# A change to a kernel

A Trainium2 kernel in raw Bass. Each change is traced through the code before it is run; then its result is given, and at the end why.

## The inputs

From the reference program:

~~~python
D_MODEL = 2048
BATCH = 1
SEQ = 256
DEPTH = 2
N_META = 16
HEAD_DIM = 64
SSM_WIDTH = D_MODEL // 2
SSM_GROUP = 16
SSM_GROUPS = SSM_WIDTH // SSM_GROUP
SSM_STATE = 64
FOX_WIDTH = D_MODEL // 4
FOX_HEADS = FOX_WIDTH // HEAD_DIM
DSA_WIDTH = D_MODEL - SSM_WIDTH - FOX_WIDTH
DSA_HEADS = DSA_WIDTH // HEAD_DIM
KV_RANK = D_MODEL // 16
IDX_HEADS = 16
IDX_DIM = 64
TOPK_MAX = 256
ROPE_THETA = 500000.0
ROT_DIM = HEAD_DIM // 4
D_FF = 11 * D_MODEL // 4
CONV_WIDTH = 3
Q_BLOCK = 128
LN_EPS = 1e-5
RMS_EPS = 1e-6
NEG_INF = -1e30
DT_MIN = 0.001
DT_MAX = 0.1
ALPHA = (2.0 * DEPTH) ** 0.25
BETA = (8.0 * DEPTH) ** -0.25
IN_SPLITS = (SSM_WIDTH, FOX_WIDTH, FOX_WIDTH, FOX_WIDTH, FOX_HEADS, DSA_WIDTH, KV_RANK,
             IDX_HEADS * IDX_DIM, IDX_DIM, IDX_HEADS)
IN_WIDTH = sum(IN_SPLITS)
SPLIT_POINTS = tuple(int(s) for s in np.cumsum(IN_SPLITS)[:-1])
GROUP_SPLIT_POINTS = (SSM_WIDTH, SSM_WIDTH + FOX_WIDTH)
kernel_name = 'hybrid_s5_fox_dsa_trunk'
~~~

The reference program's inputs, by name, type and shape:

~~~text
x: float32 [1, 256, 2048]
meta_tokens: float32 [16, 2048]
ln_in_g: float32 [2048]
ln_in_b: float32 [2048]
w_in: float32 [2, 2048, 4312]
ssm_lam_re: float32 [2, 64, 64]
ssm_lam_im: float32 [2, 64, 64]
ssm_log_dt: float32 [2, 64]
ssm_b_re: float32 [2, 64, 64, 16]
ssm_b_im: float32 [2, 64, 64, 16]
ssm_c_re: float32 [2, 64, 16, 64]
ssm_c_im: float32 [2, 64, 16, 64]
ssm_d: float32 [2, 1024]
ssm_glu_w: float32 [2, 1024, 1024]
ssm_glu_b: float32 [2, 1024]
fox_f_bias: float32 [2, 8]
kv_norm_g: float32 [2, 128]
w_kv_up: float32 [2, 128, 1024]
mix_norm_g: float32 [2, 2048]
w_out: float32 [2, 2048, 2048]
ln1_g: float32 [2, 2048]
ln1_b: float32 [2, 2048]
w_up: float32 [2, 2048, 11264]
conv_w: float32 [2, 3, 11264]
conv_b: float32 [2, 11264]
w_down: float32 [2, 5632, 2048]
ln2_g: float32 [2, 2048]
ln2_b: float32 [2, 2048]
~~~

## The kernel

This version passes the check below. Parts that the changes do not touch are left out, as marked.

~~~python
from contextlib import ExitStack
import concourse.bass as bass
import numpy as np
from concourse import mybir
F32 = mybir.dt.float32
F32R = mybir.dt.float32r
ALU = mybir.AluOpType
ACT = mybir.ActivationFunctionType
AX_X = mybir.AxisListType.X
P = 128
D_MODEL, SEQ, N_META, DEPTH = 2048, 256, 16, 2
NT = SEQ + N_META
HEAD = 64
SSM_W, GROUP, STATE = D_MODEL // 2, 16, 64
HEADS = 8
KV_RANK = 128
IDX_HEADS = 16
TOPK = min(256, SEQ // 4)
D_FF = 11 * D_MODEL // 4
ALPHA = (2.0 * DEPTH) ** 0.25
# ... lines 21 to 25 left out
TWO_PI_LOW = 6.283185
ROUND = 12582912.0
DT = D_MODEL // P
FT = D_FF // P
UT = SSM_W // P
ST = SSM_W // GROUP * STATE // P
MASK_T = 96
QT = [(s, min(MASK_T, NT - s)) for s in range(0, NT, MASK_T)]
NQ = len(QT)
KB = 4
SLOTS = 4
PHASES = {"in": (15, DT // KB, 1), "glu": (4, UT // KB, 4), "late": (2, DT // KB, 2), "gated": (8, UT // KB, 4),
          "fox": (8, 1, 1), "out": (8, 1, 8), "up": (FT, DT // KB, 2), "down": (8, FT // KB, 8)}
SPLIT = ("in", "late", "gated", "fox", "out", "up", "down")
RAMP = (8, 5)
BLOCKS_PER_LAYER = sum(g * b for g, b, _ in PHASES.values())
GROUPS_PER_LAYER = sum(g for p, (g, _, _) in PHASES.items() if p != "in")
SPLIT_PER_LAYER = sum(PHASES[p][0] * PHASES[p][1] for p in SPLIT)
def first_block(layer, phase):
    names = list(PHASES)
    return layer * BLOCKS_PER_LAYER + sum(PHASES[n][0] * PHASES[n][1] for n in names[:names.index(phase)])
def first_group(layer, phase):
    names = list(PHASES)[1:]
    return layer * GROUPS_PER_LAYER + sum(PHASES[n][0] for n in names[:names.index(phase)])
def first_split(layer, phase):
    return layer * SPLIT_PER_LAYER + sum(PHASES[n][0] * PHASES[n][1] for n in SPLIT[:SPLIT.index(phase)])
def first_low(layer, phase):
    mine = ("in",) if phase == "in" else ("late", "gated", "fox", "out", "up", "down")
# ... lines 54 to 60 stand in the diff
BLOCKS_IN = 2 * TILES_IN
WIDE = 4
WOVEN = 2 * WIDE
FIRST_BLOCKS = [0, 4, 1, 5, 2, 3, 6, 7]
AHEAD = 5
IN_ORDER = [(t, b) for b in range(2) for t in range(WIDE)] + [(t, b) for t in range(WIDE, TILES_IN) for b in range(2)]
STEPS = 2 * UT + 1
def blocks_at(step, pos):
    n = AHEAD + 7 * (step // 2) + 4 * (step % 2) + pos
    return [n] if n < BLOCKS_IN and not (step % 2 and pos == 3) else []
def tiles_before(step):
    n = AHEAD + 7 * (step // 2) + 4 * (step % 2)
    return sum(b for _, b in IN_ORDER[0:max(n, 0)])
ROPE_STEPS = {6: (0,), 7: (1, 2), 8: (3, 4), 9: (5, 6), 10: (7, 8), 13: (9,), 14: (10,), 15: (11, 12)}
ROPES = 17
LATE_ROPES = {9: 13, 10: 14, 17: 15, 18: 16}
MS_STEP = 6
KV_STEPS = {11: (0, 1), 12: (2, 3), 13: (4, 5), 14: (6, 7)}
GATE_STEP, FORMS_STEP, CUM_STEP = 8, 11, 12
SIDE = ([("rope", 0), ("ms", 0)] + [("rope", r) for r in range(1, 9)] + [("kv", t) for t in range(4)] +
        [("rope", 9), ("kv", 4), ("kv", 5), ("rope", 10), ("kv", 6), ("kv", 7), ("rope", 11), ("rope", 12)])
GELU_PARTS = {STEPS - 2: (0, UT // 2), STEPS - 1: (UT // 2, UT - 1)}
def side_bank(kind, n):
    return 2 + SIDE.index((kind, n)) % 2
CHUNKS = DT // 2
PIVOT = 4
EARLY = 6
NORM_PARTS = 1 + (DT - EARLY) // 2
SQ_DOWN = 12
SQ_PLACE = {3: 6, 4: 8, 5: 10, 6: 2, 7: 6}
LAST_T0 = (N_META - 2, N_META)
UNITS = 2 * HEADS * NQ
def unit(n):
    kind, i = n // (HEADS * NQ), n % (HEADS * NQ)
    return kind, 2 * (i // (2 * NQ)) + i % 2, i % (2 * NQ) // 2
def index_unit(n):
    return 2 * (n // (2 * NQ)) + n % 2, n % (2 * NQ) // 2
S_BANKS = (4, 5, 3)
V_BANKS = (4, 5, 7, 0, 1, 3)
Y_BANKS = (2, 2, 2, 4, 5, 6)
GATE_NORM = 3
GATED_FROM = 16
FOX_NORM = UNITS // 2 + 3
DRAIN_PARTS = {UNITS: range(0, 2), UNITS + 1: range(2, 3), UNITS + 2: range(3, 4)}
def out_banks(phase, g):
    if phase == "fox" and g == 0:
        return slice(2, 5, 2)
    first = 2 * ((g + (phase in ("fox", "out"))) % 2)
    return slice(first, first + 2, 1)
# ... lines 110 to 116 stand in the diff
PARAM = {}
_at = 0
for _name, _cols in (("lam_re", DEPTH * ST), ("lam_im", DEPTH * ST), ("log_dt", DEPTH * ST), ("powers", PW), ("ln_in_g", DT), ("ln_in_b", DT), ("ln1_g", DEPTH * DT), ("ln1_b", DEPTH * DT),
                     ("ln2_g", DEPTH * DT), ("ln2_b", DEPTH * DT), ("mix_g", DEPTH * DT),
                     ("conv", DEPTH * FT * 8), ("glu_b", DEPTH * UT),
                     ("d_skip", DEPTH * UT), ("kv_g", DEPTH), ("f_bias", DEPTH)):
    PARAM[_name] = (_at, _cols)
    _at += _cols
PARAM_COLS = _at
DECAY_COLS = PARAM["ln_in_g"][0]
def hybrid_trunk(nc, x, stream, consts, params, ssm_b, ssm_c, w_kv, out):
    with ExitStack() as ctx:
        def sem(name):
            return ctx.enter_context(nc.semaphore(name))
        base = (nc.sbuf_base + 63) // 64 * 64
        cursor = {"at": base}
        def place(name, shape, dt=F32, at=None):
            size = 4 * int(np.prod(shape[1:]))
            where = cursor["at"] if at is None else at
            t = nc.alloc_sbuf_tensor_at(name, shape, dt, offset=where)
            if at is None:
                cursor["at"] += (size + 31) // 32 * 32
            return t, where + (size + 31) // 32 * 32
        h, _ = place("h", [P, DT, NT])
        x_lo, _ = place("x_lo", [P, DT, NT], F32R, at=base)
        raw, _ = place("raw", [P, SLOTS, KB, 2 * P])
        w_hi, _ = place("w_hi", [P, SLOTS, KB, 2 * P], F32R)
        par, _ = place("par", [P, PARAM_COLS])
        ones, _ = place("ones_p", [P, P])
        rstd, _ = place("rstd", [P, NT])
        low = cursor["at"]
        x_hi, e = place("x_hi", [P, DT, NT], F32R, at=low)
        high = e
        g_both, ffn_end = place("g_both", [P, 2, FT, NT], F32R, at=high)
# ... lines 151 to 158 left out
        pivot, _ = place("pivot", [P, NT], at=e2)
        assert e <= nc.sbuf_usable_end, (e, nc.sbuf_usable_end)
        end = nc.sbuf_usable_end
        sq_first, e = place("sq_first", [P, DT, NT], at=high)
        first_pivot, _ = place("first_pivot", [P, NT], at=e)
# ... lines 164 to 167 left out
        proj, e = place("proj", [P, 36, NT], at=high)
        kv, e = place("kv", [P, 8, NT], at=e)
        y_lo = [place("gated_lo", [P, UT, NT], F32R, at=e)[0], place("attended_lo", [P, UT, NT], F32R, at=high)[0]]
        in_lo = [place("in_lo_a", [P, SLOTS // 2, KB, 2 * P], F32R, at=e)[0]]
        yssm, e = place("yssm", [P, UT, NT], at=e)
        gated_w = [place(f"gated_w{b}", [P, KB, 2 * P], F32R, at=a)[0] for b, a in enumerate(
            (high + 4 * NT * IQ0, high + 4 * NT * IQ0 + 4 * KB * 2 * P, high + 4 * NT * FV0, e))]
        wkv, e = place("wkv", [P, 1024], at=e)
        cst, e = place("cst", [P, CONST_COLS], at=e)
        ident_r, e = place("ident_r", [P, MASK_T], F32R, at=e)
        causal_r, e = place("causal_r", [P, MASK_T], F32R, at=e)
        sel_r, e = place("sel_r", [P, 2 * HEADS], F32R, at=e)
        mixer_end = e
        sq_out, _ = place("sq_out", [P, DT, NT], at=mixer_end)
        v_tok, e = place("v_tok", [P, 2, NQ, 512], at=mixer_end)
        y_tok, e = place("y_tok", [P, 2, NQ, 512], at=e)
        gate_sq, _ = place("gate_sq", [P, UT, NT], at=e - UT * NT * 4)
        work, e2 = place("work", [P, 2, NQ, NT], at=e)
        probs, e2 = place("probs", [P, 3, NT], at=e2)
        pt, e2 = place("pt", [P, 2, NQ, MASK_T], at=e2)
        relu, e2 = place("relu", [P, 4, NT], at=e2)
        dsa_bias, e = place("dsa_bias", [P, NQ, NT], F32R, at=e2)
        top8, e = place("top8", [P, NQ, 8], at=e)
        iw_tok, e = place("iw_tok", [P, NQ, 32], at=e)
        stat, e = place("stat", [P, 5, 8], at=e)
        attention_end = e
        y_at = (end - DT * NT * 4) // 32 * 32
        assert e <= y_at and w_lo_end <= y_at
        y_hi, e = place("y_hi", [P, DT, NT], F32R, at=y_at)
        b_st, e = place("b_st", [P, UT, 2, 4, GROUP], at=mixer_end)
        c_st, e = place("c_st", [P, UT, 2, 4, GROUP], at=e)
        abp, e = place("abp", [P, CH, 2, 4, 2 * GROUP], at=e)
        cap, e = place("cap", [P, 2, 2, 4, PW, 2 * GROUP], at=e)
        kexp, e = place("kexp", [P, CH, 4, 2 * GROUP], at=e)
        more_lo, e = place("in_lo_b", [P, SLOTS // 2, KB, 2 * P], F32R, at=e)
        in_lo.append(more_lo)
        abt, e = place("abt", [P, CH, 2, P], at=e)
# ... lines 205 to 211 stand in the diff
        side, e = place("side", [P, 2, NT], at=max(e, y_at + UT * NT * 4))
        cum, e = place("cum", [P, NT], F32R, at=e)
        a_re, e = place("a_re", [P, UT, 2, 4, PW], at=max(e, sq_down_end))
        a_im, e = place("a_im", [P, UT, 2, 4, PW], at=e)
        angle, e = place("angle", [P, ST, PW], at=e)
        mag, e = place("mag", [P, ST, PW], at=e)
        z_re, e = place("z_re", [P, ST], at=e)
        z_im, e = place("z_im", [P, ST], at=e)
        assert e <= end, (e, end)
        ps = ctx.enter_context(nc.psum_tensor("ps", [P, 8, 512], F32))
        def const(name, rows=P, cols=None):
            at, n = CONST[name]
            return cst[0:rows, at:at + (cols or n)]
        def rope_tile(r):
            if r < 9:
                return proj[:, IQ0 + r - 1 if r else IK, :]
            return kv[:, r - 9, :] if r < 13 else proj[:, DQ0 + r - 13, :]
        def squares_of(n):
            return (sq_down if n % 2 == 0 else sq_out) if n else sq_first
        def square_at(n, g):
            return SQ_PLACE[g] if n % 2 == 0 else 2 * g
        def squared_by(n, part):
            return 4 + NORM_PARTS * (n - 1) + part + 1
        def group_done(n, g):
            return first_group((n - 1) // 2, "out" if n % 2 else "down") + g + 3
        def w_low(phase, slot):
            if phase == "in":
# ... lines 239 to 242 left out
        def param(name, at, n=1, rows=P):
            o = PARAM[name][0] + at
            return par[0:rows, o:o + n]
# ... lines 246 to 258 left out
        turns_made, table_made, abs_made, zeroed = (sem(n) for n in ("turns_made", "table_made", "abs_made", "zeroed"))
        abp_made, abt_mm, abt_made, cap_made, k_mm, kexp_made, skip_made = (sem(n) for n in (
            "abp_made", "abt_mm", "abt_made", "cap_made", "k_mm", "kexp_made", "skip_made"))
        p_made, p_read, s_made, y_mm, y_read = (sem(n) for n in ("p_made", "p_read", "s_made", "y_mm", "y_read"))
# ... lines 263 to 282 left out
        def _(sp):
# ... lines 284 to 290 left out
            for l in range(DEPTH):
                mixer, gates, ffn = (first_block(l, p) + SLOTS for p in ("in", "glu", "late"))
                end_at = min(first_block(l + 1, "in") + SLOTS, DEPTH * BLOCKS_PER_LAYER)
                for first, last, free, count in ((mixer, gates, in_lo_made, first_low(l, "in")),
                                                 (gates, ffn, block_used, gates - SLOTS),
                                                 (ffn, end_at, lo_made, first_low(l, "late"))):
                    with sp.Fori(0, (last - first) // SLOTS) as it:
                        for b in range(SLOTS):
                            src = stream[bass.ds(it * SLOTS + (first + b), 1), :, :].rearrange("a p (k m) -> p (a k) m", k=KB)
                            sp.wait_ge(free, it * SLOTS + (count + b + 1))
                            sp.dma_start(raw[:, b, :, :], src).then_inc(w_loaded[b], 16)
            for c in range(4):
                sp.wait_ge(h_made, CHUNKS * 2 * DEPTH + 2 * (c + 1))
                sp.dma_start(out[:, 4 * c:4 * c + 4, :], h[:, 4 * c:4 * c + 4, :]).then_inc(stored, 16)
            sp.wait_ge(stored, 64)
        @block.gpsimd
        def _(pool):
            nc.gpsimd.memset(ones[:, :], 1.0).then_inc(ones_made, 1)
            for l in range(DEPTH):
                if l:
                    pool.wait_ge(mean_made, 2 * l + 1)
                else:
                    pool.wait_ge(par_loaded, 16)
                pool.dma_start(cst[:, :], consts).then_inc(mix_loaded, 16)
                pool.dma_start(wkv[:, :], w_kv[l]).then_inc(mix_loaded, 16)
                pool.dma_start(b_st[:, :, :, :, :], ssm_b[l]).then_inc(mix_loaded, 16)
                pool.dma_start(c_st[:, :, :, :, :], ssm_c[l]).then_inc(mix_loaded, 16)
                nc.gpsimd.memset(abp[:, :, :, :, :], 0.0).then_inc(zeroed, 1)
                nc.gpsimd.memset(cap[:, :, :, :, :, :], 0.0).then_inc(zeroed, 1)
# ... lines 320 to 326 stand in the diff
                return LAST_T0[0] if l == DEPTH - 1 else 0
            def products(l, phase, rhs, ready, t0=0, wide=None):
                groups, blocks, body = PHASES[phase]
                b0, g0 = first_block(l, phase), first_group(l, phase)
                s0 = first_low(l, phase)
                with ExitStack() as loop:
                    it = loop.enter_context(pe.Fori(1, groups // body)) if groups > body else 0
                    for g in range(body):
                        pe.wait_ge(psum_free, it * body + g0 + g + 1)
                        for b in range(blocks):
                            n = g * blocks + b
                            slot = (b0 + n) % SLOTS
                            pe.wait_ge(lo_made, it * (body * blocks) + (s0 + n + 1))
                            banks = out_banks(phase, g)
                            if wide:
                                wide_block(phase, slot, b, banks.start, blocks * KB, wide, ready if g == 0 else None, t0)
                            else:
                                split_block(phase, slot, b, banks, blocks * KB, rhs, ready if ready and g == 0 else None, t0)
                        if phase != "up" and g == 2:
                            pe.wait_ge(h_summed, 2 * (2 * l + (phase == "down")) + 2)
                            for k in range(2):
                                mm = pe.matmul(ps[:, 4, 0:NT], ones[:, :], hsum[:, k, :], start=k == 0, stop=k == 1)
                            mm.then_inc(pivot_made, 1)
            def split_block(phase, slot, b, banks, tiles, rhs, ready=None, t0=0, part=range(KB)):
                lo_w = w_low(phase, slot)
                for kk in part:
                    k = b * KB + kk
                    if ready and k % 2 == 0:
# ... lines 355 to 415 left out
            def layer_norm_sums(n):
                last = [(h, DT - 2), (h, DT - 1)]
                folded = [(hsum, 0), (hsum, 1)]
                for i, (part, k) in enumerate(last + folded if n % 2 else folded + last):
                    if k == DT - 2:
                        pe.wait_ge(psum_free, group_done(n, 7))
                    elif k == 0:
                        pe.wait_ge(mean_summed, n)
                    mm = pe.matmul(ps[:, 5, 0:NT], ones[:, :], part[:, k, :], start=i == 0, stop=i == 3)
                mm.then_inc(mean_made, 1)
                last = square_at(n, 7)
                for i, k in enumerate((last, last + 1, 0, 1)):
                    if i == 0:
                        pe.wait_ge(squared, squared_by(n, NORM_PARTS - 1))
                    elif i == 2:
                        pe.wait_ge(sq_summed, n + 1)
                    mm = pe.matmul(ps[:, 6, 0:NT], ones[:, :], squares_of(n)[:, k, :], start=i == 0, stop=i == 3)
                mm.then_inc(var_made, 1)
            def decay_transposes(l, m):
                pe.wait_ge(abp_made, l * UT + m + 1)
                if l * UT + m:
                    pe.wait_ge(p_read, l * UT + m)
                for i in range(2 * CH):
                    mm = pe.transpose(ps[:, 4 + i // 4, i % 4 * P:i % 4 * P + P],
                                      abp[:, i // 2, i % 2, :, :].rearrange("p e q -> p (e q)"), const("ident"))
                mm.then_inc(abt_mm, 1)
            def chunk_kernel(l, m):
                pe.wait_ge(cap_made, l * UT + m + 1)
# ... lines 444 to 450 stand in the diff
                pe.wait_ge(abt_made, l * UT + m + 1)
                if m:
                    pe.wait_ge(y_read, l * UT + m)
                for c in range(2):
                    for s in range(CH):
                        for e in range(4):
                            rows = slice(32 * e, 32 * e + 32)
                            mm = pe.matmul(ps[:, 4 + e, c * NJ:c * NJ + NJ], abt[rows, s, c, :],
                                           proj[rows, U0 + m, s * NJ:s * NJ + NJ], start=s == 0, stop=s == CH - 1)
                mm.then_inc(p_made, 1)
            def chunk_outputs(l, m):
                pe.wait_ge(skip_made, l * UT + m + 1)
                pe.wait_ge(s_made, l * UT + m + 1)
                for k in range(CH):
                    pe.matmul(ps[:, 6, k * NJ:NT], kexp[:, k, :, :].rearrange("p e q -> p (e q)"),
                              proj[:, U0 + m, 0:(CH - k) * NJ], start=k == 0, stop=False)
                for r in range(CH):
                    for c in range(2):
                        for e in range(4):
                            mm = pe.matmul(ps[32 * e:32 * e + 32, 6, r * NJ + 1:r * NJ + NJ], cap[:, m % 2, c, e, r + 1, :],
                                           states[:, e, c, 0:NJ - 1], start=False, stop=r == CH - 1 and c == 1)
                mm.then_inc(y_mm, 1)
            def in_blocks(l, blocks):
                for n in blocks:
                    if n < WOVEN:
                        if n == 0:
                            pe.wait_ge(psum_free, first_group(l, "glu") + 2)
# ... lines 478 to 488 left out
                    t0 = query_t0(l) if IQ0 <= t < IQ0 + 8 or FQ0 <= t < FQ0 + 4 else 0
# ... lines 490 to 507 left out
            def side_products(l, step, half):
# ... lines 509 to 519 left out
                if half < len(kvs):
# ... lines 521 to 523 left out
                    pe.matmul(ps[:, side_bank("kv", t), 0:NT], wkv[:, t * P:(t + 1) * P], proj[:, PADT, :],
                              start=True, stop=True).then_inc(kv_mm, 1)
            def fox_block(l, n, part=range(KB)):
                if n:
                    pe.wait_ge(psum_free, first_group(l, "fox") + n + 1)
                else:
                    pe.wait_ge(prob_made, l * UNITS + UNITS - 2)
                    pe.wait_ge(yt_made, 6 * l + NQ)
                    pe.wait_ge(ylo_made, 4 * l + 3)
                pe.wait_ge(lo_made, first_low(l, "fox") + n + 1)
                split_block("fox", (first_block(l, "fox") + n) % SLOTS, 0, out_banks("fox", n), KB,
                            lambda k: (y_hi[:, UT + k, :], y_lo[1][:, k, :]), None, query_t0(l), part)
            def late_half(l, n):
                g, b = n // 8, n // 2 % 4
                if n % 8 == 0:
                    pe.wait_ge(psum_free, first_group(l, "late") + 2 * g + 1)
                pe.wait_ge(lo_made, first_low(l, "late") + n // 2 + 1)
                split_block("late", (first_block(l, "late") + n // 2) % SLOTS, b, out_banks("late", 0), DT, x_parts, None, query_t0(l),
                            range(2 * (n % 2), 2 * (n % 2) + 2))
            def gated_half(l, n):
                g, b = n // 4, n // 2 % 2
                if n % 4 == 0:
                    pe.wait_ge(psum_free, first_group(l, "gated") + g + 2)
                pe.wait_ge(lo_made, first_low(l, "gated") + n // 2 + 1)
                split_block("gated", (first_block(l, "gated") + n // 2) % SLOTS, b, out_banks("gated", 0), UT, lambda k: (y_hi[:, k, :], y_lo[0][:, k, :]),
                            (lambda k: (ylo_made, 4 * l + k // 4 + 1)) if n < 4 else None, query_t0(l),
                            range(2 * (n % 2), 2 * (n % 2) + 2))
            def late_rope(l, r):
# ... lines 552 to 557 stand in the diff
                kind, hd, q = unit(n)
                qs, qn = QT[q]
                ke = qs + qn
                heads = [(hd, ps[0:qn, S_BANKS[n % 3], 0:ke]), (hd + 1, ps[0:qn, S_BANKS[(n + 1) % 3], 0:ke])]
                if n >= 2:
                    pe.wait_ge(prob_made, l * 48 + n - 1)
                if n == 2:
                    pe.wait_ge(psum_free, first_group(l, "late") + 2)
                query, key = (proj[:, FQ0 + hd // 2, qs:ke], proj[:, FK0 + hd // 2, 0:ke]) if kind == 0 else (
                    proj[:, DQ0 + hd // 2, qs:ke], kv[:, hd // 2, 0:ke])
                for d, s in heads:
                    rows = slice(HEAD * (d % 2), HEAD * (d % 2) + HEAD)
                    pe.matmul(s, query[rows, :], key[rows, :], start=True, stop=False)
                if kind == 0:
                    for d, s in heads:
                        rows = slice(HEAD * (d % 2), HEAD * (d % 2) + HEAD)
                        pe.matmul(s, sel_r[rows, HEADS + d:HEADS + d + 1].to_broadcast([HEAD, qn]), cum[rows, 0:ke],
                                  start=False, stop=False)
                for d, s in heads:
                    if kind == 0:
                        mm = pe.matmul(s[:, qs:ke], ident_r[0:qn, 0:qn], causal_r[0:qn, 0:qn], start=False, stop=True)
                    else:
                        mm = pe.matmul(s, ident_r[0:qn, 0:qn], dsa_bias[0:qn, q, 0:ke], start=False, stop=True)
                    mm.then_inc(score_made, 1)
            def prob_transposes(l, n):
                q = unit(n)[2]
                qs, qn = QT[q]
# ... lines 585 to 587 left out
                for c in range(q + 1):
                    ks, kn = QT[c]
                    at = (q - c) * MASK_T
# ... lines 591 to 603 left out
            def transpose_values(l, kind):
                for n in range(kind * NQ, (kind + 1) * NQ):
                    ks, kn = QT[n % NQ]
                    for t in range(4):
                        src = proj[:, FV0 + t, ks:ks + kn] if n < NQ else kv[:, 4 + t, ks:ks + kn]
                        mm = pe.transpose(ps[0:kn, V_BANKS[n], t * P:t * P + P], src, const("ident"))
                    mm.then_inc(vt_made, 1)
            def index_scores(l, n):
# ... lines 612 to 616 left out
                pe.matmul(ps[0:qn, 4 + n % 4, 0:qs + qn], proj[b, IQ0 + j // 2, qs:qs + qn],
                          proj[b, IK, 0:qs + qn], start=True, stop=True).then_inc(idx_mm, 1)
            def gate_half(l, i):
# ... lines 620 to 624 left out
                for kk in range(2 * part, 2 * part + 2):
                    for j in range(2):
                        k = n % 2 * KB + kk
                        mm = pe.matmul(ps[:, 2 * (g % 2) + j, 0:NT], raw[:, n % SLOTS, kk, j * P:j * P + P],
                                       proj[:, U0 + k, :], start=k == 0, stop=k == UT - 1)
                if part:
                    mm.then_inc(block_used, 1)
            def output_transposes(l, kind, q):
# ... lines 633 to 637 left out
                for t in range(4):
                    mm = pe.transpose(ps[:, Y_BANKS[n], t * MASK_T:t * MASK_T + qn],
# ... lines 640 to 643 left out
            for l in range(DEPTH):
# ... lines 645 to 647 left out
                pe.wait_ge(zeroed, 3 * (l + 1) + (2 if l == DEPTH - 1 else 0))
# ... lines 649 to 674 left out
                for q, (qs, qn) in enumerate(QT):
                    mm = pe.transpose(ps[0:qn, 2, 32 * q:32 * q + 24], proj[0:24, FFIW, qs:qs + qn], const("ident", 24, 24))
# ... lines 677 to 730 left out
                products(l, "down", lambda k: (g_hi[:, k, :], g_lo[:, k, :]), lambda k: (g_made, FT * l + k + 2),
                         LAST_T0[1] if l == DEPTH - 1 else 0, (lambda k: g_both[:, :, k, :]) if l == DEPTH - 1 else None)
                layer_norm_sums(ln + 1)
        @block.scalar
        def _(act):
            def cast(l, phase, n, loop=0):
# ... lines 737 to 741 left out
                act.activation(w_hi[:, slot, :, :], raw[:, slot, :, :], ACT.Copy).then_inc(hi_made, 1)
            def layer_norm(n, gain, shift, following=None):
# ... lines 744 to 755 left out
                for c in range(CHUNKS):
                    act.wait_ge(scaled, CHUNKS * n + c + 1)
                    for k in range(2 * c, 2 * c + 2):
                        last = act.activation(h[:, k, :], h[:, k, :], ACT.Identity, bias=param(shift[0], shift[1] + k),
                                              scale=param(gain[0], gain[1] + k))
                    last.then_inc(h_made, 1)
                    if n < 2 * DEPTH:
                        act.wait_ge(h_made, CHUNKS * n + c + 1)
                        act.activation(x_hi[:, 2 * c:2 * c + 2, :], h[:, 2 * c:2 * c + 2, :], ACT.Copy).then_inc(xhi_made, 1)
# ... lines 765 to 785 left out
            layer_norm(0, ("ln_in_g", 0), ("ln_in_b", 0), (0, "in"))
            for l in range(DEPTH):
                ln = 2 * l + 1
                def read_tile(n):
                    t = IN_ORDER[n][0]
                    bank = t if t < WIDE else t % 2
                    act.wait_ge(block_used, first_block(l, "in") + (n + 1 if n >= WOVEN else 6 if n < 6 else 8))
                    dst, src = proj[:, t, :], ps[:, bank, 0:NT]
                    if t < U0 + UT:
                        dst = dst.rearrange("p (r j) -> p r j", r=CH)
                        src = src.rearrange("p (j r) -> p r j", r=CH)
                    if t == FFIW:
                        for half in range(2):
                            act.activation(proj[64 * half:64 * half + 64, IK, :], ps[64:P, bank, 0:NT], ACT.Copy)
                    if l == DEPTH - 1 and (IQ0 <= t < IQ0 + 8 or FQ0 <= t < FQ0 + 4):
                        dst, src = dst[:, LAST_T0[0]:NT], src[:, LAST_T0[0]:NT]
                    act.activation(dst, src, ACT.Copy, scale=SCALE if FQ0 <= t < FQ0 + 4 else 1.0).then_inc(in_read, 1)
                def wave_table(m):
                    n = l * UT + m
                    act.wait_ge(turns_made, n + 1)
                    if n:
                        act.wait_ge(s_made, n)
                    tr = turns[:, 0, :, :]
                    act.activation(turns[:, 1, :, :], tr, ACT.Abs).then_inc(abs_made, 1)
                    act.activation(table[:, 1, :, :], tr, ACT.Sin, scale=TWO_PI_LOW)
                    act.activation(table[:, 2, :, :], tr, ACT.Sin, scale=-TWO_PI_LOW)
                    act.activation(table[:, 3, :, :], tr, ACT.Sin, scale=TWO_PI_LOW)
                    act.wait_ge(abs_made, n + 1)
# ... lines 814 to 826 stand in the diff
                    act.activation(proj[:, U0 + m, :].rearrange("p (j r) -> p r j", r=CH), ps[:, 6, 0:NT].rearrange("p (r j) -> p r j", r=CH),
                                   ACT.Copy).then_inc(y_read, 1)
                for n in range(2 * SLOTS, AHEAD + SLOTS):
                    cast(l, "in", n)
                def gelu(first, last):
                    act.wait_ge(y_read, UT * l + last)
                    u = proj[:, U0 + first:U0 + last, :]
                    act.activation(u, u, ACT.Gelu_apprx_tanh).then_inc(gelu_made, 1)
                def read_fox_values():
                    for n in range(NQ):
                        kn = QT[n][1]
                        act.wait_ge(vt_made, 6 * l + n + 1)
                        act.activation(v_tok[0:kn, 0, n, :], ps[0:kn, V_BANKS[n], :], ACT.Copy).then_inc(fox_v_made, 1)
                for step in range(STEPS):
                    m = step // 2
                    if step in GELU_PARTS:
                        gelu(*GELU_PARTS[step])
                    if step == STEPS - 1:
                        read_fox_values()
                    if step == MS_STEP + 1:
                        act.wait_ge(ckv_ms, l + 1)
                        act.activation(rstd[:, :], ps[:, side_bank("ms", 0), 0:NT], ACT.Sqrt, bias=RMS_EPS, scale=1.0 / KV_RANK).then_inc(ckv_sd, 1)
                    if step == GATE_STEP:
                        act.wait_ge(f_neg, l + 1)
                        act.activation(fgate[:, 1, :], fgate[:, 1, :], ACT.Exp).then_inc(f_exp, 1)
                        act.wait_ge(f_exp, l + 1)
                        act.activation(fgate[:, 1, :], fgate[:, 1, :], ACT.Ln, bias=1.0).then_inc(f_ln, 1)
                    kvs = KV_STEPS.get(step, ())
                    for i in range(4):
                        if i % 2 == 0 and kvs:
                            t = kvs[i // 2]
                            act.wait_ge(kv_mm, l * 8 + t + 1)
                            act.activation(kv[:, t, :], ps[:, side_bank("kv", t), 0:NT], ACT.Copy).then_inc(kv_made, 1)
# ... lines 860 to 925 left out
                def high_part(c):
# ... lines 927 to 930 left out
                    src = yssm[:, 4 * c:4 * c + 4, :] if c < 2 else proj[:, 4 * c - 8:4 * c - 4, :]
                    act.activation(y_hi[:, 4 * c:4 * c + 4, :], src, ACT.Copy).then_inc(yhi_made, 1)
                for n in range(UNITS + 3):
# ... lines 934 to 941 left out
                    if n in (7, 15):
                        g = n // 8
                        act.wait_ge(block_used, first_block(l, "late") + 4 * (g + 1))
                        t = slice(LAST_T0[0] if l == DEPTH - 1 else 0, NT)
                        act.activation(proj[:, DQ0 + 2 * g:DQ0 + 2 * g + 2, t], ps[:, 0:2, t], ACT.Copy, scale=SCALE).then_inc(psum_free, 1)
                    if 2 <= n < UNITS // 2 + 2:
# ... lines 948 to 953 left out
                        act.activation(pt[0:MASK_T, m % 2, 0:q + 1, 0:qn],
                                       ps[0:MASK_T, 6, 0:NQ * MASK_T].rearrange("p (c t) -> p c t", c=NQ)[:, 0:q + 1, 0:qn],
                                       ACT.Copy).then_inc(pt_made, 1)
                    if n >= 3:
# ... lines 958 to 962 left out
                        act.activation(y_tok[0:qn, kind, q, hd * HEAD:(hd + 1) * HEAD], ps[0:qn, 7, 0:HEAD], ACT.Copy,
# ... lines 964 to 992 left out
                def convolve(g, odd, i=0):
# ... lines 994 to 999 left out
                    act.activation(cpar[:, odd, :], src, ACT.Copy).then_inc(cpar_made, 1)
# ... lines 1001 to 1026 left out
                for n in range(4, 8 * blocks):
                    cast(l, "down", n)
                    if l + 1 < DEPTH and n == 6:
                        time_steps(l + 1)
                    if l + 1 < DEPTH and n == blocks + 4:
# ... lines 1032 to 1036 left out
                if l + 1 < DEPTH:
                    for n in range(SLOTS):
                        cast(l + 1, "in", n)
                layer_norm(ln + 1, ("ln2_g", l * DT), ("ln2_b", l * DT), (l + 1, "in") if l + 1 < DEPTH else None)
        @block.vector
        def _(dve):
# ... lines 1043 to 1114 left out
            def layer_norm(n, low_parts=None):
# ... lines 1116 to 1147 left out
                if n == 2 * DEPTH:
# ... lines 1149 to 1177 left out
            def residual(l, phase, g):
# ... lines 1179 to 1181 left out
                t0 = LAST_T0[phase == "down"] if l == DEPTH - 1 else 0
# ... lines 1183 to 1203 left out
                sums["before"] = mark(dve.tensor_tensor(h2, h2, spread(pivot[:, :], 2), ALU.add))
# ... lines 1205 to 1213 left out
            def after_down(l, g):
                bank = 2 * (g % 2)
                dve.wait_ge(block_used, first_block(l, "down") + PHASES["down"][1] * (g + 1))
                h2, t0 = h[:, 2 * g:2 * g + 2, :], LAST_T0[1] if l == DEPTH - 1 else 0
# ... lines 1218 to 1233 left out
            def turns_of(l, m):
# ... lines 1235 to 1237 left out
                mark(dve.tensor_tensor(turns[:, 0, :, :], angle[:, 4 * m:4 * m + 4, CH:PW].to_broadcast([P, 4, NJ]),
                                       spread(const("time")[:, NT // 2 - NJ // 2:NT // 2 + NJ // 2], 4), ALU.mult))
                dve.tensor_tensor(decay[:, :, :], mag[:, 4 * m:4 * m + 4, CH:PW].to_broadcast([P, 4, 2 * NJ]),
                                  spread(const("later"), 4), ALU.mult)
# ... lines 1242 to 1249 left out
            def input_terms(m):
                re, im = a_re[:, m, :, :, CH - 1::-1], a_im[:, m, :, :, CH - 1::-1]
                one, two = terms[:, 0, :, 0:CH, :], terms[:, 1, :, 0:CH, :]
                dve.tensor_tensor(one, tripled(b_st[:, m, :, :, :].rearrange("p c e q -> p (c e) q"), CH, 2),
                                  tripled(re.rearrange("p c e k -> p (c e) k"), GROUP, 3), ALU.mult)
                for c in range(2):
                    last = dve.tensor_tensor(two[:, 4 * c:4 * c + 4, :, :], tripled(b_st[:, m, 1 - c, :, :], CH, 2),
                                             tripled(im[:, c, :, :], GROUP, 3), ALU.mult)
                mark(last)
            def input_powers(l, m):
                n = l * UT + m
                dve.wait_ge(zeroed, 3 * (l + 1))
# ... lines 1262 to 1264 left out
                for half in range(2):
                    rows = slice(64 * half, 64 * half + 64)
                    last = dve.tensor_tensor(
                        abp[rows, :, :, :, GROUP * half:GROUP * half + GROUP].rearrange("p s c e q -> p (c e) s q"),
                        terms[rows, 0, :, 0:CH, :], terms[rows, 1, :, 0:CH, :], ALU.subtract)
                last.then_inc(abp_made, 1)
            def output_terms(l, m):
# ... lines 1272 to 1274 left out
                for c in range(2):
                    last = dve.tensor_tensor(terms[:, 1, 4 * c:4 * c + 4, :, :], tripled(c_st[:, m, 1 - c, :, :], PW, 2),
                                             tripled(a_im[:, m, c, :, :], GROUP, 3), ALU.mult)
                mark(last)
            def output_powers(l, m):
# ... lines 1280 to 1283 left out
                for half in range(2):
                    rows = slice(64 * half, 64 * half + 64)
                    last = dve.tensor_tensor(
                        cap[rows, m % 2, :, :, :, GROUP * half:GROUP * half + GROUP].rearrange("p c e k q -> p (c e) k q"),
                        terms[rows, 0, :, :, :], terms[rows, 1, :, :, :], ALU.add)
                last.then_inc(cap_made, 1)
            def kernel_skip(l, m):
                n = l * UT + m
                dve.wait_ge(kexp_made, n + 1)
                dve.scalar_tensor_tensor(out=kexp[:, 0, :, :], in0=const("ident").rearrange("p (e q) -> p e q", e=4),
                                         scalar=param("d_skip", n), in1=kexp[:, 0, :, :], op0=ALU.mult, op1=ALU.add).then_inc(skip_made, 1)
            t1, t2, z = (rot[:, c, :, :, :] for c in range(3))
            def turn_sums(l, m):
                n = l * UT + m
                sums = ps[:, 4:8, 0:2 * NJ].rearrange("p e (c j) -> p e c j", c=2)
# ... lines 1299 to 1302 left out
            def scan_sums(l, m):
# ... lines 1304 to 1306 left out
                mark(dve.tensor_tensor_scan(z.rearrange("p e c j -> p (e c j)"), decay[:, :, :].rearrange("p e j -> p (e j)"),
# ... lines 1308 to 1312 left out
            def make_states(l, m):
# ... lines 1314 to 1317 left out
                dve.tensor_tensor(states[:, :, :, :], t1, t2, ALU.add).then_inc(s_made, 1)
# ... lines 1319 to 1377 left out
            for l in range(DEPTH):
# ... lines 1379 to 1383 left out
                def scale_outputs(first, last):
                    count = last - first
                    one, two, three = (t.rearrange("p a b t -> p (a b t)")[:, 0:4 * count * GROUP].rearrange(
                        "p (u e q) -> p u e q", u=count, e=4) for t in (t1, t2, z))
                    zr, zi = (tripled(z[:, 4 * first:4 * last].rearrange("p (u e) -> p u e", e=4), GROUP, 3) for z in (z_re, z_im))
                    c_re, c_im = c_st[:, first:last, 0, :, :], c_st[:, first:last, 1, :, :]
# ... lines 1390 to 1406 left out
                def side_work(step, half):
# ... lines 1408 to 1412 left out
                    if step == MS_STEP and half == 0:
                        dve.wait_ge(in_read, l * TILES_IN + FFIW + 1)
                        dve.tensor_tensor(side[:, 1, :], proj[:, CKV, :], proj[:, CKV, :], ALU.mult).then_inc(ckv_sq, 1)
                    if step == MS_STEP + 1 and half == 1:
# ... lines 1417 to 1419 left out
                        dve.scalar_tensor_tensor(out=proj[:, PADT, :], in0=proj[:, CKV, :], scalar=param("kv_g", l), in1=rstd[:, :],
                                                 op0=ALU.mult, op1=ALU.mult).then_inc(ckv_normed, 1)
                    if step == GATE_STEP and half == 0:
                        mark(dve.tensor_scalar(fx, proj[0:8, FFIW, :], param("f_bias", l, rows=8), None, ALU.add))
                        after()
                        dve.scalar_tensor_tensor(out=fe, in0=fx, scalar=-1.0, in1=fx, op0=ALU.mult, op1=ALU.min).then_inc(f_neg, 1)
                    if step == FORMS_STEP and half == 1:
                        mark(dve.tensor_scalar(cum[:, :], const("time"), 0.0, None, ALU.mult))
                        mark(dve.tensor_copy(ident_r[:, :], const("ident", cols=MASK_T)))
                        mark(dve.tensor_copy(causal_r[:, :], const("causal")))
                        mark(dve.tensor_copy(sel_r[:, :], const("sel")))
# ... lines 1431 to 1445 left out
                for step in range(STEPS):
# ... lines 1447 to 1463 left out
                    else:
# ... lines 1465 to 1476 left out
                        if step in (1, 3):
                            dve.wait_ge(s_made, l * UT + m + 1)
# ... lines 1479 to 1482 left out
                for q, (qs, qn) in enumerate(QT):
                    last = dve.tensor_scalar(iw_tok[0:qn, q, 0:24], ps[0:qn, 2, 32 * q:32 * q + 24], IDX_HEADS ** -0.5, None,
                                             ALU.mult)
                last.then_inc(iw_made, 1)
# ... lines 1487 to 1491 left out
                def gate_apply(g):
                    dve.wait_ge(psum_free, first_group(l, "glu") + g + 3)
                    y2 = yssm[:, 2 * g:2 * g + 2, :]
                    dve.tensor_tensor(y2, y2, proj[:, U0 + 2 * g:U0 + 2 * g + 2, :], ALU.mult).then_inc(glu_made, 1)
# ... lines 1496 to 1521 left out
                for q, (qs, qn) in enumerate(QT):
                    d = work[0:qn, 0, q, qs:qs + qn]
                    marks.append(mark(dve.tensor_tensor(d, d, const("causal", qn, qn), ALU.add)))
# ... lines 1525 to 1532 left out
                def sparse_bias():
# ... lines 1534 to 1537 left out
                    for q, (qs, qn) in enumerate(QT):
# ... lines 1539 to 1541 left out
                        last = dve.scalar_tensor_tensor(out=dsa_bias[0:qn, q, qs:qs + qn], in0=work[0:qn, 1, q, qs:qs + qn],
                                                        scalar=-NEG, in1=const("causal", qn, qn), op0=ALU.mult, op1=ALU.add)
                    last.then_inc(bias_made, 1)
# ... lines 1545 to 1552 left out
                def output_read(kind, q):
# ... lines 1554 to 1556 left out
                    for t in range(4):
                        last = dve.tensor_scalar(proj[:, 4 * kind + t, qs:qs + qn], ps[:, Y_BANKS[n], t * MASK_T:t * MASK_T + qn],
                                                 param("mix_g", l * DT + UT + 4 * kind + t), None, ALU.mult)
                        if t == 3:
                            last.then_inc(yt_made, 1)
                def low_y(c):
                    dve.wait_ge(yhi_made, 4 * l + c + 1)
                    src = yssm[:, 4 * c:4 * c + 4, :] if c < 2 else proj[:, 4 * c - 8:4 * c - 4, :]
                    dve.tensor_tensor(y_lo[c // 2][:, 4 * (c % 2):4 * (c % 2) + 4, :], src, y_hi[:, 4 * c:4 * c + 4, :].bitcast(F32),
                                      ALU.subtract).then_inc(ylo_made, 1)
                for n in range(UNITS + 2):
# ... lines 1568 to 1572 left out
                    if n >= 2:
# ... lines 1574 to 1576 left out
                        if m >= UNITS // 2:
                            dve.wait_ge(ptr_made, l * UNITS + m + 1)
                            dve.wait_ge(o_made, l * UNITS + m - 1)
                            dve.tensor_copy(pt[0:MASK_T, m % 2, 0:q + 1, 0:qn],
                                            ps[0:MASK_T, 6, 0:NQ * MASK_T].rearrange("p (c t) -> p c t", c=NQ)[:, 0:q + 1, 0:qn]
# ... lines 1582 to 1598 left out
                    if GATE_NORM + 4 <= n < GATE_NORM + 8:
                        for k in range(2 * (n - GATE_NORM - 4), 2 * (n - GATE_NORM - 4) + 2):
                            last = dve.scalar_tensor_tensor(out=yssm[:, k, :], in0=yssm[:, k, :], scalar=param("mix_g", l * DT + k),
                                                            in1=rstd[:, :], op0=ALU.mult, op1=ALU.mult)
                        if k % 4 == 3:
                            last.then_inc(ymul, 1)
# ... lines 1605 to 1661 left out
                def convolve(g, odd, i=0):
# ... lines 1663 to 1665 left out
                    for tap in (1, 2):
                        if tap == 2:
                            dve.wait_ge(conv1_made, i * 2 + 2 * n + 2)
                        for j in range(2):
                            last = dve.scalar_tensor_tensor(
# ... lines 1671 to 1673 left out
                            if tap == 1:
                                last.then_inc(conv1_made, 1)
                    last.then_inc(psum_free, 1)
# ... lines 1677 to 1701 left out
                for g in range(8):
                    for n in range(4, blocks + 4):
                        if g * blocks + n < 8 * blocks:
                            low_part(l, "down", g * blocks + n)
                        if l + 1 < DEPTH and g == 0 and n == 8:
                            decay_angles(l + 1)
                        if l + 1 < DEPTH and g == 1 and n == 8:
# ... lines 1709 to 1725 left out
                layer_norm(ln + 1, (l + 1, "in") if l + 1 < DEPTH else None)
# ... lines 1727 to 1739 left out
def constants():
    c = np.zeros((P, CONST_COLS), np.float32)
    def put(name, a):
        at, n = CONST[name]
# ... lines 1744 to 1761 left out
    put("causal", np.where(np.arange(MASK_T)[None, :] <= np.arange(MASK_T)[:, None], 0.0, NEG))
    sel = np.zeros((P, 2 * HEADS))
    put("later", np.tile(np.arange(2 * NJ) % NJ > 0, (P, 1)))
    for part in (slice(r, r + HEADS) for r in (0, 32, 64, 96)):
        sel[part] = np.concatenate([np.eye(HEADS), -np.eye(HEADS)], 1)
    put("sel", sel)
    return c
def lay_out(i):
# ... lines 1770 to 1772 left out
    for l in range(DEPTH):
        w = i["w_in"][l]
        at = np.cumsum([0, 1024, 512, 512, 512, 8, 512, 128, 1024, 64, 16])
# ... lines 1776 to 1798 left out
    put("conv", taps.reshape(DEPTH, 4, 2, FT, P).transpose(4, 0, 3, 1, 2).reshape(P, -1))
    for name in ("lam_re", "lam_im"):
        put(name, i["ssm_" + name].reshape(DEPTH, ST, 2, STATE).transpose(2, 3, 0, 1).reshape(P, -1))
    put("log_dt", np.broadcast_to(i["ssm_log_dt"].reshape(DEPTH, ST, 2, 1), (DEPTH, ST, 2, STATE)
                                  ).transpose(2, 3, 0, 1).reshape(P, -1))
    def states_first(a, axes):
        return np.stack([x.reshape(DEPTH, UT, 4, 2, *x.shape[2:]).transpose(axes) for x in a], 4).reshape(DEPTH, P, UT, 2, 4, GROUP)
# ... lines 1806 to 1820 left out
~~~

## The check

Each version is built for the chip and then run in the instruction-level simulator with its race detector on. The run must end, and the outputs must be finite and agree with the reference within bounds. A version can fail by a data race, a semaphore race, a deadlock, NaN or inf, wrong values, a read of memory that it has not written, or a refusal by the build. The simulator fills memory that was never written with NaN and refuses most reads of bytes that still belong to an earlier tile. The race detector takes semaphore waits and drains, with what follows from them, as order. Queue order serves between TensorE's matmuls and transposes, except in the row-tile case below; on another engine it does not order a compute instruction's write after an earlier compute instruction's read, whatever the distance. It also counts as data races, when nothing orders them, two engines on one PSUM bank and 32-partition quadrant, reads included; two matmuls from different row tiles of one tiling mode into one bank and quadrant; and two Pool instructions in which different Q7 cores both read or both write the same 16 partitions, the cores being counted from each operand's start partition. A wait on an engine's compute instruction covers its earlier compute instructions. Most reads of SBUF or PSUM bytes last written under another tensor's name are refused, padding included.

## Change 1, to the kernel above

~~~diff
--- before.py
+++ after.py
@@ -54,7 +54,7 @@
     size = {p: PHASES[p][0] * PHASES[p][1] for p in mine}
     return layer * sum(size.values()) + sum(size[p] for p in mine[:mine.index(phase)])
 U0, CKV, FFIW, IQ0, FK0, FV0, FQ0, DQ0, IK, PADT = 0, 8, 9, 10, 18, 22, 26, 30, 34, 35
-CH = 4
+CH = 2
 NJ = NT // CH
 PW = CH + 1
 TILES_IN = 2 * PHASES["in"][0]
@@ -110,7 +110,7 @@
 CONST = {}
 _at = 0
 for _name, _cols in (("ident", P), ("ones", P), ("perm", P), ("rope_c", NT), ("rope_s", NT), ("time", NT),
-                     ("causal", MASK_T), ("sel", 2 * HEADS), ("later", NT // 2)):
+                     ("causal", MASK_T), ("sel", 2 * HEADS), ("later", 2 * NJ)):
     CONST[_name] = (_at, _cols)
     _at += _cols
 CONST_COLS = _at
@@ -205,7 +205,7 @@
         terms, e = place("terms", [P, 2, 8, PW, GROUP], at=e)
         table, e = place("table", [P, 4, 4, NJ], at=e)
         turns, e = place("turns", [P, 2, 4, NJ], at=e)
-        decay, e = place("decay", [P, 4, 2 * NJ], at=e)
+        decay, _ = place("decay", [P, 4, 2 * NJ], at=high + 4 * NT * DQ0)
         states, e = place("states", [P, 4, 2, NJ], at=e)
         rot, e = place("rot", [P, 3, 4, 2, NJ], at=e)
         fgate, e = place("fgate", [8, 2, NT], at=e)
@@ -320,7 +320,9 @@
                 nc.gpsimd.memset(kexp[:, :, :, :], 0.0).then_inc(zeroed, 1)
                 if l == DEPTH - 1:
                     nc.gpsimd.memset(proj[:, IQ0:IQ0 + 8, 0:LAST_T0[0]], 0.0).then_inc(zeroed, 1)
-                    nc.gpsimd.memset(proj[:, FQ0:FQ0 + 8, 0:LAST_T0[0]], 0.0).then_inc(zeroed, 1)
+                    nc.gpsimd.memset(proj[:, FQ0:FQ0 + 4, 0:LAST_T0[0]], 0.0).then_inc(zeroed, 1)
+                    pool.wait_ge(s_made, UT * (l + 1))
+                    nc.gpsimd.memset(proj[:, DQ0:DQ0 + 4, 0:LAST_T0[0]], 0.0).then_inc(zeroed, 1)
         @block.tensor
         def _(pe):
             def query_t0(l):
@@ -444,7 +446,7 @@
                 pe.wait_ge(p_read, l * UT + m + 1)
                 for c in range(2):
                     for e in range(4):
-                        mm = pe.matmul(ps[32 * e:32 * e + 32, 6, 0:P], abp[:, CH - 1, c, e, :],
+                        mm = pe.matmul(ps[32 * e:32 * e + 32, 6, 0:32 * CH], abp[:, CH - 1, c, e, :],
                                        cap[:, m % 2, c, e, 0:CH, :].rearrange("p k q -> p (k q)"), start=c == 0, stop=c == 1)
                 mm.then_inc(k_mm, 1)
             def chunk_sums(l, m):
@@ -552,6 +554,8 @@
                 pe.wait_ge(roped, l * ROPES + r)
                 if r == 13:
                     pe.wait_ge(glu_sd, l + 1)
+                    if l == DEPTH - 1:
+                        pe.wait_ge(zeroed, 3 * (l + 1) + 3)
                 pe.wait_ge(psum_free, first_group(l, "late") + (r - 13) // 2 + 1 + 2)
                 pe.matmul(ps[:, rope_bank(r), 0:NT], const("perm"), rope_tile(r), start=True, stop=True).then_inc(rot_made, 1)
             def score_pair(l, n):
@@ -814,13 +818,13 @@
                     act.activation(table[:, 0, :, :], turns[:, 1, :, :], ACT.Sin, bias=HALF_PI, scale=-TWO_PI_LOW).then_inc(table_made, 1)
                 def read_transposes(m):
                     act.wait_ge(abt_mm, l * UT + m + 1)
-                    act.activation(abt[:, :, :, :].rearrange("p s c q -> p (s c q)").rearrange("p (b t) -> p b t", b=2), ps[:, 4:6, :],
+                    act.activation(abt[:, :, :, :].rearrange("p s c q -> p (s c q)"), ps[:, 4, 0:2 * CH * P],
                                    ACT.Copy).then_inc(abt_made, 1)
                 def read_kernel(m):
                     act.wait_ge(k_mm, l * UT + m + 1)
                     for e in range(4):
                         rows = slice(32 * e, 32 * e + 32)
-                        last = act.activation(kexp[rows, :, e, :], ps[rows, 6, 0:P].rearrange("p (k q) -> p k q", k=CH), ACT.Copy)
+                        last = act.activation(kexp[rows, :, e, :], ps[rows, 6, 0:32 * CH].rearrange("p (k q) -> p k q", k=CH), ACT.Copy)
                     last.then_inc(kexp_made, 1)
                 def read_outputs(m):
                     act.wait_ge(y_mm, l * UT + m + 1)
~~~

### Trace

1. The diff, hunk by hunk.
- `CH` 4 to 2: `NJ` 68 to 136, `PW` 5 to 3. This resizes `abp`, `cap`, `kexp`, `abt`, `terms`, `table`, `turns`, `decay`, `states`, `rot`, the power tables and the S5 loops over `CH`.
- The `"later"` constant becomes `2 * NJ` = 272 columns, from 136.
- `decay` moves to `high + 4 * NT * DQ0`, inside `proj`, and no longer advances `e`.
- The last layer's Pool memset of `proj[:, FQ0:FQ0 + 8]` is split into tiles 26..29, a wait on `s_made`, then tiles 30..33. `zeroed` gets one more increment.
- The `chunk_kernel` output in bank 6 becomes `0:32 * CH` = 64 columns.
- `late_rope` with r == 13 waits in the last layer for `zeroed >= 3*(l+1)+3`.
- `read_transposes` reads bank 4 alone. `read_kernel` reads 64 columns of bank 6.

2. Shapes on PE and ACT.
`decay_transposes` runs i = 0..3, so `4 + i // 4` = 4 and the columns are 0..511. `read_transposes` copies `2*CH*P` = 512 columns into `abt` [P,2,2,128], also 512.
In `chunk_kernel`, `cap[..., 0:CH, :]` is 2×32 = 64 columns, equal to the output, and `kexp[rows, :, e, :]` is [2,32].
`chunk_sums` writes `c*NJ : c*NJ+NJ`, up to column 272 of 512.
`chunk_outputs` with k = 0 writes 0:272 from `0:2*136`. With k = 1 it writes 136:272 from 0:136. The state matmuls write 1:136 and 137:272, and `r + 1` ≤ 2 < PW.
The time window `NT//2 - NJ//2 : NT//2 + NJ//2` is 68:204, which is 136 wide. All printed shapes agree.

3. `scale_outputs` takes `4*count*GROUP` elements out of a `rot` slice of 4×2×NJ, which grows from 544 to 1088. It still fits. `put("later", ...)` makes `2*NJ` columns, matching the constant. The fill of `"powers"` is left out.

4. SBUF space, in bytes per partition, along the chain from `mixer_end`.
- Shrinking: `abp` 4096→2048 (-2048), `cap` 10240→6144 (-4096), `kexp` 2048→1024 (-1024), `abt` 4096→2048 (-2048), `terms` 5120→3072 (-2048), `decay` leaves the chain (-2176). Sum -13440.
- Growing: `table` 4352→8704 (+4352), `turns` +2176, `states` +2176, `rot` 6528→13056 (+6528), `cst` +544. Sum +15776.
- Net +2336 before `side`. After it, `a_re` and `a_im` lose 512 each, and `angle` and `mag` lose 256 each, -1536 in all.
The worst case is about +800 bytes, and the `max(...)` placements may absorb it. The attention chain grows by 544 against `assert e <= y_at`. `CONST`-relative slack and `sq_down_end` cannot be formed from the printed lines, so this stays a small open risk of a build refusal.

5. Where `decay` lies. It holds 4×272×4 = 4352 bytes = 4 tiles of NT floats, so it covers exactly `proj` tiles 30..33, the DQ tiles. `IK` = 34 is untouched.
Who else touches tiles 30..33 during the S5 steps? `read_tile` writes `proj[:, t, :]` for t < `TILES_IN` = 30. `ROPE_STEPS` covers ropes 0..12, and `rope_tile` maps these to IQ, IK and `kv`. `gated_w` sits at IQ0 (tiles 10..17), FV0 (22..25) and `e`. None reach tile 30.

6. The first write of `decay` in a layer against earlier tenants. At `high` lie `sq_first` (16 tiles, with `first_pivot` at tile 16) and `g_both` (88 tiles), so `g_both` covers tiles 30..33. Could `turns_of(l+1, 0)` write `decay` while the down matmuls still read `g_both`?
The printed down loop calls `decay_angles(l + 1)` early. The hook at g == 1 has its body left out, and so has the call site of `turns_of`.
`turns` and `table` are written alongside `decay`. They lie past `mixer_end` = high + 36+8+8 tiles + 4096 + `cst`, which is inside `g_both`'s 95744 bytes. Only `a_re` onward is placed beyond `sq_down_end` for early work. So `turns_of` cannot run during the down phase, and whatever orders `turns` after the FFN also orders `decay`.
On DVE, the write of `decay` for m+1 after `scan_sums(m)` keeps its old order, since name and code are unchanged.

7. The semaphore `zeroed`. Layer 0 counts 1, 2, 3. Layer 1 counts `abp` 4, `cap` 5, `kexp` 6, IQ 7, FQ 8, DQ 9.
PE's `3*(l+1) + 2` = 8 still means FQ is done. The new wait is 6+3 = 9. All increments come from Pool in sequence, and each value is unique.
Is there a cycle? Pool waits for `s_made >= 16`, the last `make_states` of layer 1. That needs PE's S5 work, which waits only for 8. `late_rope(1, 13)` comes in the attention units, after the steps. No cycle forms.

8. The DQ memset against reads of `decay`. `scan_sums` reads `decay` on DVE before `make_states` increments `s_made`. A wait on that instruction covers DVE's earlier ones, so the memset follows the last scan. It writes columns 0:14 under `proj`.

9. The ACT write of DQ: `act.activation(proj[:, DQ0 + 2*g : ..., t], ps[:, 0:2, t])` at n = 7 and 15. It overwrites `decay` bytes that DVE read. Is it ordered?
ACT earlier waits in `read_outputs(7)` for `y_mm >= l*UT+8`. `chunk_outputs` waited `s_made >= l*UT+m+1` before that. The chain DVE → PE → ACT closes it.
In layer 0, t = 0:272, so all four tiles are rewritten under `proj`. In layer 1, t = 14:272 is disjoint from the memset's 0:14, and together they cover every byte.

10. Reads of DQ under `proj`. `late_rope` reads the whole tile. In layer 1 it needs the memset, which the wait for 9 supplies at r = 13. Ropes 14..16 follow on PE behind that wait.
DVE's rope work on those tiles follows `rot_made`, incremented after the wait, though its body is left out. Could DVE read the tile ahead of `rot_made`, on `psum_free` alone? The printed lines do not show it.
`score_pair` of kind 1 starts at unit 24, after the late ropes at units 9, 10, 17 and 18. It is therefore behind the wait on PE.

11. Pool neighbours. The IQ and FQ memsets were already consecutive, both on all 128 partitions from partition 0, so each core keeps its own 16 partitions. The DQ memset has the same form on different bytes, and no cross-core overlap arises.

12. PSUM. Bank 5 is no longer used by the transposes. Bank 4 is still guarded by `p_read` before the transposes and `abt_made` before `chunk_sums`.
In `chunk_sums` each bank's c = 1 group starts only after its c = 0 group has stopped. The Trainium skill, PSUM — Partial Sum Buffer, states that a first matmul clears the bits and not the data, so the c = 0 sums survive. The four row tiles go to four separate banks.

13. Values. The angle is `angle[CH]` × centred time. The step `CH` halves while the range of centred time doubles. The scan is twice as long in fp32, which is a small change.

14. Weighing. No printed line shows a certain fault. What remains open is the space total, up by at most about 800 bytes, and any constant tied to CH = 4 in omitted code. The riskiest new access is the aliasing of `decay` with the DQ tiles. It is closed by `pool.wait_ge(s_made, UT * (l + 1))`, by `pe.wait_ge(zeroed, 3 * (l + 1) + 3)` and by the `y_mm` chain to ACT. The forecast is that the version passes.

Verdict before the run: it passes the check (chance of passing: 69 in 100).

### Result

The version passed the check. It also gave the right result on a Trainium2 chip.

## Why change 1 passed

A near version read memory that it had not written, or went out of bounds:

~~~text
RuntimeError: Attempt to read data for sbuf tensor proj_70 (id: 27) accessed memory that's potentially conflicting with
  - decay_108 (line 136, 
~~~

From that version to this one:

~~~diff
--- before.py
+++ after.py
@@ -322,4 +322,6 @@
                     nc.gpsimd.memset(proj[:, IQ0:IQ0 + 8, 0:LAST_T0[0]], 0.0).then_inc(zeroed, 1)
                     nc.gpsimd.memset(proj[:, FQ0:FQ0 + 4, 0:LAST_T0[0]], 0.0).then_inc(zeroed, 1)
+                    pool.wait_ge(s_made, UT * (l + 1))
+                    nc.gpsimd.memset(proj[:, DQ0:DQ0 + 4, 0:LAST_T0[0]], 0.0).then_inc(zeroed, 1)
         @block.tensor
         def _(pe):
@@ -553,4 +555,6 @@
                 if r == 13:
                     pe.wait_ge(glu_sd, l + 1)
+                    if l == DEPTH - 1:
+                        pe.wait_ge(zeroed, 3 * (l + 1) + 3)
                 pe.wait_ge(psum_free, first_group(l, "late") + (r - 13) // 2 + 1 + 2)
                 pe.matmul(ps[:, rope_bank(r), 0:NT], const("perm"), rope_tile(r), start=True, stop=True).then_inc(rot_made, 1)
~~~

The weakest place is the new home of `decay`: `at=high + 4 * NT * DQ0` with 4×272×4 = 4352 bytes, exactly `proj` tiles 30..33. DVE writes all of these bytes under the name `decay`. In layer 0 the ACT copy into `proj[:, DQ0 + 2 * g:DQ0 + 2 * g + 2, t]` rewrites columns 0:272. In the last layer `t` starts at `LAST_T0[0]` = 14, yet `late_rope` reads the whole `rope_tile(r)`.

The deciding rule is the check's: most reads of bytes last written under another tensor's name are refused. The near version lacks the DQ memset, so columns 0:14 still belong to `decay`. Its message names that pair, `proj_70` against `decay_108`. The reading instruction is not printed; it is likely the `late_rope` matmul at r = 13.

Three lines close it. `nc.gpsimd.memset(proj[:, DQ0:DQ0 + 4, 0:LAST_T0[0]], 0.0)` rewrites those columns. `pool.wait_ge(s_made, UT * (l + 1))`, 16, places it after the last scan over `decay`. `pe.wait_ge(zeroed, 3 * (l + 1) + 3)`, 9, holds the rope until Pool's ninth increment. The passing kernel needed neither wait: `decay` lay elsewhere, and its early memset of `FQ0:FQ0 + 8` covered tiles 26..33. No chip result is given for the near version.

The trace in hindsight. The forecast was right. Steps 5 and 7 to 10 decided it: `decay` on tiles 30..33, columns 0:14 from the memset, 14:272 from ACT, waits at 16 and 9. Step 6 argues from a false address. Its `mixer_end` omits `ident_r`, `causal_r` and `sel_r` (832 bytes). With them `mixer_end` is `high` + 67840, `table` starts at `high` + 98560 and `turns` at `high` + 107264. Both lie past the 95744 bytes of `g_both`, so an overlap with `g_both` does not show that `turns_of` follows the down matmuls. The result settles the doubts of steps 4 and 14: the layout fits and no omitted code breaks at `CH = 2`. Several steps rested on left-out lines. Step 6 inferred when `turns_of` runs, and step 8 assumed `scan_sums` precedes `make_states`. Step 9 took the wait on `y_mm` for m = 7 from an unprinted call, and step 10 read `LATE_ROPES` keys as units and could not see DVE's rope. Step 12 saw both waits printed but not the line that increments `p_read`, and step 13 guessed the meaning of `angle`.

To carry over. When a scratch buffer is moved onto tiles of another tensor, list every byte later read under the old name and find who rewrites it after the scratch's last read, including columns that a special-cased layer skips. A fill that used to run early must then be ordered after the scratch's last reader and before its first consumer, as the two waits do here.
